# A change to a kernel

A Trainium2 kernel in raw Bass. Each change is traced through the code before it is run; then its result is given, and at the end why.

## The inputs

From the reference program:

~~~python
D_MODEL = 1024
BATCH = 1
SEQ = 256
DEPTH = 2
GRID_W = 64
N_Q_HEADS = 8
N_KV_HEADS = 2
HEAD_DIM = 64
Q_BLOCK = 128
ROPE_THETA = 10000.0
ATTN_WIDTH = N_Q_HEADS * HEAD_DIM
KV_WIDTH = N_KV_HEADS * HEAD_DIM
SGU_GROUPS = 8
SGU_WIDTH = 512
SGU_GROUP_DIM = SGU_WIDTH // SGU_GROUPS
SGU_CHUNK = 128
Q_END = ATTN_WIDTH
K_END = Q_END + KV_WIDTH
V_END = K_END + KV_WIDTH
Z_END = V_END + 2 * SGU_WIDTH
GA_END = Z_END + D_MODEL
IN_COLS = GA_END + D_MODEL
N_EXPERTS = 64
TOP_K = 8
N_GROUPS = 8
TOPK_GROUPS = 4
EXPERT_FF = 256
SHARED_FF = 256
ROUTED_SCALE = 2.5
MOE_BLOCK = 128
ALPHA = (2 * DEPTH) ** 0.25
BETA = (8 * DEPTH) ** -0.25
CTX_LEN = 256
N_MIXERS = 2
N_ATT = (DEPTH + 1) // 2
N_RWKV = DEPTH // 2
ATT_Q_HEADS = D_MODEL // HEAD_DIM
ATT_KV_HEADS = ATT_Q_HEADS // 4
ATT_GROUP = ATT_Q_HEADS // ATT_KV_HEADS
WINDOW = 128
BLOCK = 128
ROPE_BASE = 10000.0
RWKV_HEADS = D_MODEL // HEAD_DIM
DECAY_LORA = 64
ICLR_LORA = 64
GATE_LORA = 128
D_FF = 4 * D_MODEL
def setup_inputs(seed=0):
    out = dict(first_inputs(seed))
    for name, value in second_inputs(seed + 1).items():
        if name != "x":
            out[name + "_2"] = value
    return out
def setup_inputs(seed=0):
    import zlib
    import numpy as np
    out = dict(_drawn_inputs(seed))
    spreads = {}
    factors = {'q_scale': 8.0,
     'k_scale': 8.0,
     'sgu_ln_g': 8.0,
     'sgu_ln_b': 8.0,
     'b_spatial': 8.0,
     'w_branch_a': 2.785,
     'att_q_gain_2': 8.0,
     'att_k_gain_2': 8.0,
     'att_sink_2': 8.0,
     'rwkv_w1_2': 5.009,
     'rwkv_w2_2': 4.826,
     'rwkv_gn_g_2': 2.769,
     'rwkv_gn_b_2': 28.036}
    for name, (base, spread) in spreads.items():
        noise = np.random.default_rng([zlib.crc32(name.encode()), seed]).standard_normal(out[name].shape)
        drawn = base * np.exp(spread * noise) if base else spread * noise
        out[name] = jnp.asarray(drawn.astype(out[name].dtype))
    for name, factor in factors.items():
        out[name] = (out[name] * factor).astype(out[name].dtype)
    return out
~~~

## The kernel

This version passes the check below. Parts that the changes do not touch are left out, as marked.

~~~python
import math
from itertools import chain, groupby
from contextlib import ExitStack
import numpy as np
import concourse.bass as bass
from concourse import mybir
from concourse.alu_op_type import AluOpType as ALU
ACT = mybir.ActivationFunctionType
F32 = mybir.dt.float32
F32R = mybir.dt.float32r
AX = mybir.AxisListType.X
ALPHA = 4.0 ** 0.25
NRING = 5
# ... lines 14 to 34 left out
ARENA = 35144
EXPM05 = math.exp(-0.5)
class Values:
# ... lines 38 to 41 left out
    def last(self, *keys):
# ... lines 43 to 45 left out
        self.sem, self.at, self.n = sem, at, 0
# ... lines 47 to 57 left out
        self.tiles, self.of = tiles, {}
        self.restart()
    def restart(self):
        self.freed, self.turn, self.among = [() for _ in self.tiles], 0, range(8)
    def take(self, key, *freed):
        i = self.among[self.turn % len(self.among)]
        self.turn += 1
        return self.hold(i, key, *freed)
    def hold(self, i, key, *freed):
        old, self.freed[i], self.of[key] = self.freed[i], freed, self.tiles[i]
        return self.tiles[i], old
class Slots:
    def __init__(self, tiles, places, landed):
        self.places, self.tiles, self.landed, self.of, self.at = places, tiles, landed, {}, {}
        self.restart()
    def restart(self):
        self.used, self.turn, self.size = [() for _ in self.tiles], 0, NRING
    def take(self, key, used):
        i = self.turn % self.size
        self.turn = i + 1
        old, self.used[i], self.of[key], self.at[key] = self.used[i], used, self.tiles[i], self.places[i]
        return i, self.tiles[i], old
# ... lines 80 to 90 left out
        self.e, self.done = e, done
# ... lines 92 to 99 left out
class VectorSteps:
    def __init__(self, e, done):
        self.e, self.done = e, done
    def tt(self, out, a, b, op, key=None):
        self.e.wait_ge(*self.done.now())
        self.e.tensor_tensor(out, a, b, op).then_inc(*self.done(key))
    def stt(self, out, a, s, b, op0, op1, key=None):
        self.e.wait_ge(*self.done.now())
        self.e.scalar_tensor_tensor(out, a, s, b, op0, op1).then_inc(*self.done(key))
# ... lines 109 to 117 left out
    def rcp(self, out, a, key=None):
        self.e.wait_ge(*self.done.now())
        self.e.reciprocal(out, a).then_inc(*self.done(key))
# ... lines 121 to 138 left out
    def scan(self, out, a, b, key=None):
# ... lines 140 to 148 left out
    ins = None
    for i, (a, b) in enumerate(pairs):
        ins = pe.matmul(out, a, b, start=start and i == 0, stop=stop and i == len(pairs) - 1)
    return ins
def program(nc, D, out):
    ctx = ExitStack()
    with ctx:
        def sb(name, n):
            return ctx.enter_context(nc.sbuf_tensor(name, [128, n], F32))
        at = Values()
# ... lines 159 to 164 left out
        arena = sb("arena", ARENA + NRING * 2048)
# ... lines 166 to 181 left out
        flags = ctx.enter_context(nc.sbuf_tensor("flags", [128, 320], mybir.dt.int32))
        psum = Banks([ctx.enter_context(nc.psum_tensor(f"ps{i}", [128, 512], F32)) for i in range(8)])
        over_pe = signal("pe_over")
        over_act = signal("act_over")
        over_dve = signal("dve_over")
        over_landed = [signal(f"over_landed{l}") for l in range(2)]
        made = signal("pe_made")
        acted = signal("act_did")
        formed = signal("dve_did")
        filled = signal("pool_did")
        out_landed = signal("out_landed")
        tables = {name: signal("s_" + name) for name in
                  ("vecs", "cond", "ltri", "tri", "x", "router", "gate_bias_2", "gate_bias_5", "mixer", "moe", "attention",
                   "scan", "order")}
        place = [ARENA + (NRING - 1 - i) * 2048 for i in range(NRING + NEXTRA)]
        tiles = [arena[:, o:o + 2048] for o in place]
        weights = Slots(tiles, place, [signal(f"landed{i}") for i in range(NRING + NEXTRA)])
        VO = D["voff"]
        rw, rb, ltri, tri = (routing[:, i:j] for i, j in ((0, 512), (512, 576), (576, 640), (640, 832)))
        gate = [gates[:, 0:1024], gates[:, 1024:2048]]
        cr = condr[:, :].rearrange("p (k c) -> p k c", k=8)
        mv2 = mod2[:, :].rearrange("p (l v k s) -> p l v k s", l=2, v=6, k=8)
        XC = gates
        X = [XS[:, :].rearrange("p (k t) -> p k t", k=8), XC[:, :].rearrange("p (k t) -> p k t", k=8)]
        scanm = rw
        def vec(name, n=8):
            o = VO[name]
            return vecs[:, o:o + n]
        def keep_warm(pe, b, n):
            for _ in range(n):
                pe.matmul(b[:, 0:256], ident[:, :], condr[:, 0:256], start=True, stop=True)
        def carve(o, *sizes, end=ARENA):
            parts = []
            for n in sizes:
                parts.append(arena[:, o:o + n])
# ... lines 217 to 219 left out
        def load(sp, key, used, src, parts=None, also=()):
            i, tile, old = weights.take(key, [used, *also])
# ... lines 222 to 228 left out
        def freed(pe, old):
            for key in old:
                reach(pe, *at[key])
        def reach(pe, sem, n):
            if reached.get(sem, 0) < n:
                pe.wait_ge(sem, n)
                reached[sem] = n
        VECTORS = [(0, v) for v in range(6)] + [(1, v) for v in range(6)]
        FROM = (2, 8, 12)
        partial = [arena[:, ARENA - (NAHEAD + 1) * 2048 + i * 1024:ARENA - (NAHEAD + 1) * 2048 + i * 1024 + 1024] for i in range(2)]
# ... lines 239 to 247 left out
        def partial_dve(dve, do, n):
# ... lines 249 to 252 left out
            for k in (2 * q, 2 * q + 1):
# ... lines 254 to 256 left out
                else:
                    do.stt(a, src, cond[:, k:k + 1], a, ALU.mult, ALU.add, ("summed", n) if k % 2 else None)
        def sums_of_partial_pe(pe, u):
# ... lines 260 to 262 left out
            if v in (2, 5):
                for h in range(2):
                    b, old = psum.take(("mod sums", u, h), ("mod added", u, h))
                    freed(pe, old)
                    ins = pe.matmul(b[:, :], ones[:, :], a[:, h * 512:h * 512 + 512], start=True, stop=True)
            else:
                b, old = psum.take(("mod sums", u, 0), ("mod added", u, 0))
# ... lines 270 to 273 left out
        def mods_dve(dve, do, u):
            l, v = VECTORS[u]
            dve.wait_ge(*at["mod sums", u])
            if v in (2, 5):
                dve.wait_ge(*at["gate bias", l, v])
                for h in range(2):
                    dst = gate[v // 3][:, h * 512:h * 512 + 512]
                    do.tt(dst, psum.of["mod sums", u, h][:, :], dst, ALU.add, ("mod added", u, h))
            else:
                o = l * 32 + {0: 0, 1: 1, 3: 2, 4: 3}[v] * 8
                do.stt(mod1[:, o:o + 8], psum.of["mod sums", u, 0][:, 0:8], 1.0 if v in (1, 4) else 0.0,
                       vecs[:, VO[f"b_ada{l}"] + o - l * 32:VO[f"b_ada{l}"] + o - l * 32 + 8], ALU.add, ALU.add,
                       ("mod added", u, 0))
# ... lines 287 to 289 left out
        later = [[arena[:, 25120 + i * 2048 + c * 1024:26144 + i * 2048 + c * 1024] for c in range(2)] for i in range(2)]
# ... lines 291 to 299 left out
        def later_dve(dve, do, i):
            for m in range(len(LATER_AT)):
                if LATER_AT[m] == i:
# ... lines 303 to 306 left out
                    for k in (2 * q, 2 * q + 1):
                        src = piece[:, k % 2 * 1024:k % 2 * 1024 + 1024]
                        for c in range(2):
# ... lines 310 to 312 left out
                            else:
                                do.stt(a, src, f, a, ALU.mult, ALU.add, ("later summed", m) if k % 2 and c else None)
# ... lines 315 to 362 left out
        def mods(blk, l, *vs):
            return at.last(*[("mod", blk, l, v, 3) for v in vs])
# ... lines 365 to 389 left out
        def dve_pump(dve):
# ... lines 391 to 396 left out
            def closes(n, blk, l, v, q):
# ... lines 398 to 404 left out
                do.stt(mod2[:, o:o + 4].rearrange("p (c s) -> p c s", c=2), tmp, 0.0, bc(vecs[:, bo:bo + 2], 2, 2),
# ... lines 406 to 410 left out
        def turned_pe(pe, l, which, ready):
# ... lines 412 to 415 left out
            if l or which:
                keep_warm(pe, psum.of["turned", l, which, 0], 7 if which else 22)
# ... lines 418 to 474 left out
        class Heads:
# ... lines 476 to 487 left out
            def order(self):
                late, back = [], []
                def used(h, g):
# ... lines 491 to 673 left out
        def mixer_pool(pool, l):
# ... lines 675 to 677 left out
            pool.dma_start(rw, D["router_w"][l]).then_inc(*tables["router"](None, 16))
            pool.dma_start(rb, D["router_b"][l].partition_broadcast(128)).then_inc(*tables["router"](("router", l), 16))
            for dst, src in ((M.gain, D["qk_gain"][l].partition_broadcast(128)), (M.tabs, D["rope1"]),
# ... lines 681 to 684 left out
                pool.dma_start(dst, src).then_inc(*tables["mixer"](("mixer", l), 16) if dst is M.ws else tables["mixer"](None, 16))
        def gate_bias(pool, l, v):
            if l:
                ended(pool, ("mixer" if v == 2 else "moe", 0), "dve")
            pool.dma_start(gate[v // 3], D["b_gate"][l][(v // 3) * 1024:(v // 3) * 1024 + 1024].partition_broadcast(128)) \
                .then_inc(*tables[f"gate_bias_{v}"](("gate bias", l, v), 16))
# ... lines 691 to 965 left out
        def moe_pool(pool, l):
            ended(pool, ("mixer", l), "pe", "act", "dve")
            pool.dma_start(E.order, D["order"]).then_inc(*tables["order"](("order", l), 16))
            pool.dma_start(E.lg, D["ln2_g"][l].partition_broadcast(128)).then_inc(*tables["moe"](None, 16))
            pool.dma_start(E.lb, D["ln2_b"][l].partition_broadcast(128)).then_inc(*tables["moe"](("moe", l), 16))
# ... lines 971 to 995 left out
        def moe_pe(pe, l):
# ... lines 997 to 1079 left out
            for p, new, Q, ks in rounds(l):
                if new is not None:
                    ws = [[weights.of[name, l, e] for name in ("w_gate", "w_up")] for e in places_of(new)]
# ... lines 1083 to 1109 left out
                if new is not None:
# ... lines 1111 to 1116 left out
                    hidden(0, "w_gate").then_inc(*made(("gate", l, new)))
# ... lines 1118 to 1134 left out
                if new is not None:
                    hidden(1, "w_up").then_inc(*made(("up", l, new)))
# ... lines 1137 to 1183 left out
                def add(nh):
# ... lines 1185 to 1190 left out
                    ins.then_inc(*made(("added", l, p, nh)))
# ... lines 1192 to 1201 left out
        def moe_act(act, l):
# ... lines 1203 to 1212 left out
            act.wait_ge(*at["shared gate", l])
# ... lines 1214 to 1224 left out
            for p, new, Q, ks in rounds(l):
                if p >= 0:
                    act.wait_ge(*at["st out", l, p])
                    for nh in range(2):
                        act.wait_ge(*at["yd", l, p, nh])
                        if p:
                            act.wait_ge(*at["added", l, p - 1, nh])
                        do.act(E.YH[:, nh * 512:nh * 512 + 512], psum.of["yd", l, p, nh][:, :], ACT.Copy,
                               ("yh", l, p, nh), scale=E.ws[p % 2])
                if new is not None:
                    act.wait_ge(*at["up", l, new])
# ... lines 1236 to 1254 left out
        def moe_dve(dve, l):
# ... lines 1256 to 1266 left out
            both = E.HX[:, 512:768].rearrange("p (g r c) -> p g r c", g=16, r=2)
# ... lines 1268 to 1318 left out
            dve.wait_ge(*at["order", l])
# ... lines 1320 to 1348 left out
            for p, new, Q, ks in rounds(l):
# ... lines 1350 to 1377 left out
                if new == SHARE:
                    dve.wait_ge(*at["shared a", l])
                    dve.wait_ge(*at["shared up", l])
# ... lines 1381 to 1397 left out
            dve.wait_ge(*at["added", l, NR - 1, 0])
            gated(0, 0)
            dve.wait_ge(*at["added", l, NR - 1, 1])
# ... lines 1401 to 1442 left out
        def eighths_act(act, do, key, l, which, streams, m, added):
            for k in range(8):
                act.wait_ge(*at[*added, k])
# ... lines 1446 to 1611 left out
        def b_heads():
            return Heads("att", [1] * 16 + [2] * 16,
# ... lines 1614 to 1618 left out
                         lambda G: B.ov[:, G % 2 * 4:G % 2 * 4 + 4, B.first(8 * G) * 256:B.first(8 * G) * 256 + 256], B.mk, B.sk,
                         lambda h: 0 if h in OUT_AT else 1)
        def attention_pool(pool):
            ended(pool, ("moe", 1), "pe")
            pool.dma_start(B.gain, D["gain2"].partition_broadcast(128)).then_inc(*tables["attention"](None, 16))
            pool.dma_start(B.tabs, D["rope2"]).then_inc(*tables["attention"](None, 16))
            pool.dma_start(B.mask, D["mask"]).then_inc(*tables["attention"](None, 16))
            pool.dma_start(B.sk, D["sink"].partition_broadcast(128)).then_inc(*tables["attention"]("attention", 16))
# ... lines 1627 to 1643 left out
        def turning_pe(pe, s, src, warm=0):
            sv = src.rearrange("p (t n) -> p t n", t=2)
            for k2 in range(4):
                b, old = psum.take(("columns", s, k2), ("columns out", s, k2))
                freed(pe, old)
                if k2 == 0 and warm:
                    keep_warm(pe, b, warm)
# ... lines 1651 to 1657 left out
        def attention_pe(pe, pump):
# ... lines 1659 to 1688 left out
            keep_warm(pe, b, 6)
            for a in (6, 7):
                reach(pe, *at["qkT 2 out", a])
            def projected(mt, s, *done):
                w = weights.of["w_o", mt // 2].rearrange("p (k c) -> p k c", k=8)
                reach(pe, *at["w_o", mt // 2])
                b, old = psum.take(("attended", mt, s), ("attention added", mt, *done))
# ... lines 1696 to 1699 left out
            def context_out(h):
                if h in OUT_AT:
                    for G in range(2):
                        for i in range(2):
                            reach(pe, *at["att", "back out", G, i])
                    projected(h - OUT_AT[0], 1, "context")
            attend_pe(pe, pump, b_heads(), context_out)
            for G in range(4):
                for i in range(2):
                    reach(pe, *at["att", "back out", G, i])
# ... lines 1710 to 1739 left out
        def attention_dve(dve, pump):
# ... lines 1741 to 1761 left out
            for i, t in BLOCKS:
# ... lines 1763 to 1777 left out
                do.rcp(ss, ss)
# ... lines 1779 to 1785 left out
            def context_added(h):
                mt = h - OUT_AT[0] - 1
                if 0 <= mt < 8:
                    x = X[1][:, mt, :]
                    dve.wait_ge(*at["attended", mt, 1])
                    do.stt(x, psum.of["attended", mt, 1][:, 0:256], mv2[:, 0, 2, mt, 1:2], x, ALU.mult, ALU.add,
                           ("attention added", mt, "context"))
            attend_dve(dve, pump, b_heads(), context_added)
            for mt in range(8):
                dve.wait_ge(*at["attended", mt, 0])
                add_gated(do, 0, 0, mt, psum.of["attended", mt, 0], 1, ("attention added", mt))
            end("attention", "dve", formed)
        class ScanMemory:
            def __init__(self):
                r, k_, kk, b_, sg0, sg1, vT, z0, z1, self.cs, self.bo, self.kvec = carve(
                    0, *[2048] * 7, 512, 512, 1088, 128, 8)
                self.base = 7 * 2048 + 1024 + 1088 + 128 + 8
# ... lines 1803 to 1805 left out
                xg, xx, aT, mixa, mixb, mixc, kd, lo0, lo1, s0, s1, self.rows, self.R1 = carve(
                    self.base, *[2048] * 7, *[256] * 4, 512, 256)
                mixv, self.AB = carve(self.base + 18480 - 2048, 2048, 16)
                self.xx, self.aT, self.xg = v8(xx), v8(aT), v8(xg)
                self.mixed = v8(mixa), v8(mixb), v8(mixc), v8(mixv)
                self.sq = self.r, self.mixed[0]
                self.Rs = stage[:, 256:512], self.R1
                self.h, self.shift = X[1], (self.r, self.xx)
                self.low = lo0, lo1
                self.Y = self.sg
                self.kd = v8(kd)
                self.SG = s0, s1
                self.rec, self.mix0 = v8(tiles[3]), v8(tiles[4])
                self.G = [self.r, v8(tiles[4])]
# ... lines 1820 to 1825 stand in the diff
        class ScanBuffers:
            def __init__(self, d):
                (AR, BK, C, Ep, pc, GB, GK, GL0, GL1, Xn, Xt, Y, BN, KN, VN) = carve(
                    R.base + d * 9240, 1024, 1024, 512, 520, 16, 1024, 1024, *[512] * 8)
                self.AR, self.BK, self.GB, self.GK = (
                    a.rearrange("p (a e t) -> p a e t", a=8, e=2) for a in (AR, BK, GB, GK))
                self.GL = [v8(GL0), v8(GL1)]
                self.Xn, self.Xt, self.Y, self.C = (v8(a) for a in (Xn, Xt, Y, C))
                self.BKN, self.VU = [v8(BN), v8(KN)], [v8(VN), self.C]
                self.T, self.U1 = self.GL[0], self.Xn
# ... lines 1836 to 1843 left out
        def rwkv_pool(pool):
            ended(pool, ("mlp", 0), "pe", "act", "dve")
            pool.dma_start(R.cs, D["scan_c"]).then_inc(*tables["scan"](None, 16))
            pool.dma_start(R.bo, D["blockones"]).then_inc(*tables["scan"](None, 16))
            pool.dma_start(tri[:, 0:160], D["heads"]).then_inc(*tables["scan"]("scan", 16))
            pool.wait_ge(*at["scan"])
# ... lines 1850 to 1862 left out
        def features_sp(sp, s):
# ... lines 1864 to 1869 left out
            load(sp, ("a2", s), ("up a", s, 0, 3), D["a2"])
            load(sp, ("w1", s), ("low w", s), D["w1"])
            load(sp, ("w2", s), ("up w", s, 1, 3), D["w2"])
            if s == 0:
                for d in range(2):
                    load(sp, ("g1", d), ("gate low", d), D["g1"][d])
                    load(sp, ("g2", d), ("gate up", d, 3), D["g2"][d])
# ... lines 1877 to 1895 left out
        def features_pe(pe, s):
# ... lines 1897 to 1899 left out
            def lora(name, src, m, n, low, nd):
# ... lines 1901 to 1908 left out
                if name == "w":
                    b, old = psum.take(("up w", s, 0, 0), ("up w out", s, 0, 1))
                    freed(pe, old)
                    keep_warm(pe, b, 2)
                reach(pe, *at["low " + name + " out", s])
                for d in range(nd):
                    for q in range(4):
                        if (name, d, q) != ("w", 0, 0):
                            b, old = psum.take(("up " + name, s, d, q), ("up " + name + " out", s, d, 2 * q + 1))
# ... lines 1918 to 1922 left out
                        ins.then_inc(*made(("up " + name, s, d, q)))
# ... lines 1924 to 1927 left out
            reach(pe, *at["scan"])
# ... lines 1929 to 1934 left out
            for d in lora("w", R.mixed[2], 3, 128, R.low[0], 2):
                if d == 0:
                    spread_pe(pe, ("kk", s), R.rows, ("kk inverse", s), 0 if s else 7)
            if s == 0:
                for d in range(2):
                    w = weights.of["g1", d][:, 0:1024].rearrange("p (k c) -> p k c", k=8)
                    b, old = psum.take(("gate low", d), ("gate low out", d))
# ... lines 1942 to 1944 left out
                    group(pe, b[:, 0:256], [(w[:, k, :], R.xg[:, k, :]) for k in range(8)]).then_inc(*made(("gate low", d)))
                for d in range(2):
                    w = weights.of["g2", d]
                    reach(pe, *at["g2", d])
                    reach(pe, *at["gate low out", d])
                    for q in range(4):
                        b, old = psum.take(("gate up", d, q), ("gate up out", d, q))
# ... lines 1952 to 1956 left out
                        ins.then_inc(*made(("gate up", d, q)))
            end(("features", s), "pe", made)
        def head_sum(pe, b, k, src):
            j = 32 * (k % 4)
            return pe.matmul(b[j:j + 32, k // 4 * 256:k // 4 * 256 + 256], tri[:, 0:32], src[:, k, :], start=True, stop=True)
        def spread_pe(pe, key, rows, ready, warm=0):
            for j in range(4):
                _, old = psum.take((key, "spread", j), (key, "spread out", j))
                freed(pe, old)
            keep_warm(pe, psum.of[key, "spread", 0], warm)
            reach(pe, *at[ready])
            for h in range(2):
                for j in range(4):
                    ins = pe.matmul(psum.of[key, "spread", j][:, h * 256:h * 256 + 256], tri[32 * j:32 * j + 32, 32:160],
                                    rows[32 * j:32 * j + 32, h * 256:h * 256 + 256], start=True, stop=True)
                    if h:
                        ins.then_inc(*made((key, "spread", j)))
        def spread_dve(dve, do, key, dst, done=None):
            for j in range(4):
                dve.wait_ge(*at[key, "spread", j])
                do.tt(dst[:, j:8:4, :], dst[:, j:8:4, :], psum.of[key, "spread", j][:, :].rearrange("p (c t) -> p c t", c=2),
                      ALU.mult, (key, "spread out", j))
        def sums_pe(pe, key, src, ready):
            reach(pe, *at["scan"])
# ... lines 1981 to 1987 left out
        def features_act(act, s, before):
            do, key = ScalarSteps(act, acted), ("scan", s)
            if s == 1:
                eighths_act(act, do, key, 1, 0, [1], R, ("mlp added", 0, 1))
# ... lines 1992 to 1998 left out
            def lora(name, n, func, low, bias_of, outs):
                act.wait_ge(*at["low " + name, s])
                do.act(low[0:n, :], psum.of["low " + name, s][0:n, 0:256], func, ("low " + name + " out", s))
                for d, dst in enumerate(outs):
                    for q in range(4):
                        act.wait_ge(*at["up " + name, s, d, q])
                        for c in range(2):
                            mt = 2 * q + c
                            do.act(dst[:, mt, :], psum.of["up " + name, s, d, q][:, c * 256:c * 256 + 256], ACT.Sigmoid,
                                   ("up " + name + " out", s, d, mt), bias=bias_of(d)[:, mt:mt + 1])
            wide(1, R.k, range(4))
            lora("a", 64, ACT.Copy, R.low[1], lambda d: vec("a0"), [R.aT])
            act.wait_ge(*at["kk sums", s])
            do.act(R.rows, psum.of["kk sums", s][:, :], ACT.Sqrt, ("kk root", s))
            lora("w", 128, ACT.Tanh, R.low[0], lambda d: vec(f"w0_{d}"), R.sg)
            if s == 0:
                for d in range(2):
                    act.wait_ge(*at["gate low", d])
                    do.act(R.SG[d], psum.of["gate low", d][:, 0:256], ACT.Sigmoid, ("gate low out", d))
                for d in range(2):
                    for q in range(4):
                        act.wait_ge(*at["gate up", d, q])
                        do.cp(R.G[d][:, 2 * q:2 * q + 2, :], halves_of(("gate up", d, q)), ("gate up out", d, q))
# ... lines 2022 to 2030 left out
        def decays_dve(dve, s, d):
            do, sg = VectorSteps(dve, formed), R.sg[d].rearrange("p k t -> p (k t)")
            dve.wait_ge(*at["up w out", s, d, 7])
            for q in range(4):
                f = slice(q * 512, q * 512 + 512)
                do.scan(sg[:, f], scanm, sg[:, f])
                yield
        def shift_dve(do, s):
# ... lines 2039 to 2042 left out
            do.stt(xx, xx, 0.5, h, ALU.mult, ALU.subtract, ("shifted", s))
        def mix(do, s, m, dst):
            mu = vec(f"mu{m}")
            m = {0: 0, 1: 3, 2: 1, 3: 2, 4: 4, 5: 5}[m]
            for k in range(8):
                do.stt(dst[:, k, :], R.shift[s][:, k, :], mu[:, k:k + 1], R.h[:, k, :], ALU.mult, ALU.add, ("mix", s, m, k))
# ... lines 2049 to 2051 left out
        def context_dve(dve, do):
            do.ts(R.kvec, vec("k_a"), -1.0, 1.0, ALU.mult, ALU.add)
# ... lines 2054 to 2057 left out
            eighths_dve(dve, do, ("scan", 1), 1, 0, [1], R)
            dve.wait_ge(*at[("scan", 1), "normed", 1, 7])
            shift_dve(do, 1)
            mixtures(do, 1)
        def features_dve(dve, s, before):
            do, key = VectorSteps(dve, formed), ("scan", s)
# ... lines 2064 to 2081 left out
            for h in range(2):
                f = slice(4 * h, 4 * h + 4)
                dve.wait_ge(*at["up a out", s, 0, 4 * h + 3])
# ... lines 2085 to 2105 left out
        def steps(s, d):
            order = list(chunks(d))
# ... lines 2108 to 2121 left out
        def scan_pe(pe, s, d):
# ... lines 2123 to 2159 left out
            def read(y, G, away):
# ... lines 2161 to 2183 left out
            for j, c, z, _ in steps(s, d):
# ... lines 2185 to 2218 left out
                for lev in range(1, 5):
# ... lines 2220 to 2224 left out
                    if (s, d, j) == (0, 0, 3):
# ... lines 2226 to 2231 left out
                        ins.then_inc(*made(("bonus", lev - 1)))
# ... lines 2233 to 2260 left out
                last, = alternate(by_state(t))
                last.then_inc(*made(key("t")))
# ... lines 2263 to 2266 left out
                last, = alternate(heads(b, m.Xt, m.T, cross=True))
                last.then_inc(*made(key("u1")))
# ... lines 2269 to 2272 left out
                last, = alternate(heads(b, m.GL[1], m.U1, cross=True))
                last.then_inc(*made(key("w")))
                yield
                if s == 0:
                    y = two_banks("y")
                    last, = alternate(read(y, m.GK, False))
                    last.then_inc(*made(key("y values")))
                b = bank(key("u"), key("u out", 0), key("u out", 1))
                reach(pe, *at[key("w out")])
                last, = alternate(heads(b, m.Xt, m.T, cross=True))
                last.then_inc(*made(key("u")))
                if s == 0:
                    reach(pe, *at[key("y values")])
                    last, = alternate(read_state(y))
                    last.then_inc(*made(key("y state")))
# ... lines 2288 to 2292 left out
                last, = alternate(to_state(dz))
                last.then_inc(*made(key("dz")))
                if s == 0:
                    reach(pe, *at[key("y state")])
                    last, = alternate(read(y, m.GB, True))
                    last.then_inc(*made(key("y")))
                yield
        def scan_act(act, s, d):
# ... lines 2301 to 2308 left out
            def decays(j, c):
# ... lines 2310 to 2312 left out
                if d:
                    act.wait_ge(*at["from the end", s, d, c])
# ... lines 2315 to 2323 left out
            for j, c, _, after in steps(s, d):
# ... lines 2325 to 2335 left out
                for lev in range(1, 5):
# ... lines 2337 to 2341 left out
                    if lev == 4:
# ... lines 2343 to 2345 left out
                        for h, o in enumerate((slice(0, 64), slice(64, 128))):
# ... lines 2347 to 2364 left out
                if s == 0:
                    act.wait_ge(*at[key("y")])
                    for h in range(2):
                        do.cp(R.Y[d][:, 4 * h:4 * h + 4, c * 64:c * 64 + 64], half_of(key("y", h)), key("y out", h))
                    if (d, j) == (0, 3):
                        act.wait_ge(*at["bonus", "out", 3])
                        for k in range(8):
                            do.act(R.bonus[:, k, :], R.bonus[:, k, :], ACT.Identity, "bonus done" if k == 7 else None,
                                   bias=vec("gn_b")[:, k:k + 1])
                yield
        def scan_dve(dve, s, d):
# ... lines 2376 to 2378 left out
            def from_the_end(c):
                sums = R.sg[d][:, :, c * 64:c * 64 + 64]
                do.tt(m.Ep[:, :, 1:65], bc(sums[:, :, 63], 2, 64), sums, ALU.subtract)
                do.cp(m.Ep[:, :, 0], sums[:, :, 63], ("from the end", s, d, c))
            def scaled(j, c):
                t = slice(c * 64, c * 64 + 64)
# ... lines 2385 to 2387 left out
                do.stt(m.AR[:, :, 0, :], R.kk[:, :, t], -1.0, m.after, ALU.mult, ALU.mult, ("ar", s, d, c) if s else None)
                if s == 0:
                    do.tt(m.AR[:, :, 1, :], R.rec[:, :, t], m.until, ALU.mult, ("ar", s, d, c))
            dve.wait_ge(*at["scan"])
            if d == 0:
                do.ms(m.Ep[:, :, 0:1], 1.0)
            for j, c, z, after in steps(s, d):
# ... lines 2395 to 2423 left out
                for lev in range(1, 5):
                    dve.wait_ge(*at[key("ax", lev)])
                    do.tt(m.Y, bank(key("ax", lev)), bc(m.I, 1, 8), ALU.add, key("ax out", lev))
# ... lines 2427 to 2429 left out
                    if (s, d, j) == (0, 0, 3):
                        q = lev - 1
                        dve.wait_ge(*at["wide out", 0, 2, 3])
                        dve.wait_ge(*at["bonus", q])
                        do.tt(R.bonus[:, 2 * q:2 * q + 2, :], R.vT[:, 2 * q:2 * q + 2, :],
                              psum.of["bonus", q][:, :].rearrange("p (c t) -> p c t", c=2), ALU.mult, ("bonus", "out", q))
# ... lines 2436 to 2452 left out
        def scan_pool(pool, s, d):
            do, m = VectorSteps(pool, filled), SB[d]
            def grown(j, c):
                t = slice(c * 64, c * 64 + 64)
                if j:
                    pool.wait_ge(*at["bkn", s, d, chunks(d)[j - 1], 1])
                pool.wait_ge(*at["inverse", s, d, c])
                do.tt(m.BK[:, :, 0, :], R.b[:, :, t], m.C, ALU.mult, ("b", s, d, c))
                do.tt(m.BK[:, :, 1, :], R.k[:, :, t], m.C, ALU.mult, ("k", s, d, c))
            for j, c, z, after in steps(s, d):
# ... lines 2463 to 2473 left out
                for lev in range(1, 5):
# ... lines 2475 to 2479 left out
                    if (s, d, j) == (0, 0, 1):
                        pool.wait_ge(*at["gate low", 1])
                        do.tt(R.bonus[:, 2 * lev - 2:2 * lev, :], R.rec[:, 2 * lev - 2:2 * lev, :], R.k[:, 2 * lev - 2:2 * lev, :],
# ... lines 2483 to 2489 left out
        def with_ahead(scan, ahead):
            for _ in scan:
                next(ahead, None)
                yield
        def idle(n):
            for _ in range(n):
                yield
        AHEAD = ("scan", 0)
        def ahead_pe(pe):
            yield from idle(5)
            norm_pe(pe, AHEAD, 0, R.sq[0])
            yield from idle(28)
# ... lines 2502 to 2514 left out
        def ahead_act(act):
            do, ab = ScalarSteps(act, acted), R.AB[:, 0:8]
            for q in range(4):
                f = slice(2 * q, 2 * q + 2)
                do.act(R.sq[0][:, f, :], X[0][:, f, :], ACT.Square, (AHEAD, "squared", 0) if q == 3 else None)
                yield
            yield from idle(2)
            norm_root(act, do, AHEAD, 0, R.Rs[0])
            yield from idle(4)
# ... lines 2524 to 2527 left out
            yield from idle(21)
# ... lines 2529 to 2534 left out
        def ahead_dve(dve):
            do, ab = VectorSteps(dve, formed), R.AB[:, 0:8]
            h, xx = R.h, R.shift[0]
            yield from idle(7)
            do.stt(ab, mv2[:, 1, 1, :, 0], 1.0, vec("n1g1"), ALU.add, ALU.mult)
            dve.wait_ge(*at[AHEAD, "root", 0])
            for t in (slice(0, 128), slice(128, 256)):
                do.rcp(R.Rs[0][:, t], R.Rs[0][:, t])
                yield
            for q in range(4):
                f = slice(2 * q, 2 * q + 2)
# ... lines 2546 to 2549 left out
            yield from idle(2)
            for q in range(4):
                f = slice(2 * q, 2 * q + 2)
# ... lines 2553 to 2558 left out
            for q in range(4):
                f = slice(2 * q, 2 * q + 2)
                do.stt(xx[:, f, :], xx[:, f, :], 0.5, h[:, f, :], ALU.mult, ALU.subtract, ("shifted", 0) if q == 3 else None)
                yield
            for k in range(8):
                do.stt(R.mix0[:, k, :], xx[:, k, :], vec("mu0")[:, k:k + 1], h[:, k, :], ALU.mult, ALU.add, ("mix", 0, 0, k))
                yield
        def read_pe(pe, d):
            sums_pe(pe, ("mean", d), R.Y[d], ("y out", 0, d, chunks(d)[-1], 1))
            yield
            b, old = psum.take(("var sums", d), ("var root", d))
            freed(pe, old)
            for k in range(8):
                if k % 2 == 0:
                    reach(pe, *at["square", d, k // 2])
# ... lines 2574 to 2581 stand in the diff
                act.wait_ge(*at[("mean", d), "out", q])
                do.act(R.tq[d][:, 2 * q:2 * q + 2, :], R.Y[d][:, 2 * q:2 * q + 2, :], ACT.Square, ("square", d, q))
            yield
# ... lines 2585 to 2591 stand in the diff
                dve.wait_ge(*at[("mean", d), q])
                do.stt(Yd[:, 2 * q:2 * q + 2, :], psum.of[("mean", d), q][:, :].rearrange("p (c t) -> p c t", c=2), -1.0 / 64,
# ... lines 2594 to 2613 stand in the diff
        def rwkv_pe(pe):
            for s in (1, 0):
                features_pe(pe, s)
                in_turn(s, *(chain(scan_pe(pe, s, d), read_pe(pe, d)) if s == 0 else with_ahead(scan_pe(pe, s, d), ahead_pe(pe) if d == 0 else iter(()))
# ... lines 2618 to 2636 stand in the diff
            for s, before in ((1, ("mlp", 0)), (0, ("scan", 1))):
                features_act(act, s, before)
                ended(act, ("features", s), "pe", "dve")
                ways = [chain(scan_act(act, s, d), read_act(act, d)) if s == 0 else
                        with_ahead(scan_act(act, s, d), ahead_act(act) if d == 0 else iter(())) for d in range(2)]
                in_turn(s, *ways, between(values_act(act, s), ways[1], 5))
                end(("scan", s), "act", acted)
            end("read out", "act", acted)
        def rwkv_dve(dve):
            do = VectorSteps(dve, formed)
            for s, before in ((1, ("mlp", 0)), (0, ("scan", 1))):
                features_dve(dve, s, before)
                ended(dve, ("features", s), "pe", "act")
                ways = [chain(scan_dve(dve, s, d), read_dve(dve, d)) if s == 0 else
# ... lines 2651 to 2659 stand in the diff
            end("read out", "dve", formed)
        out_tmp = carve(0, 2048)[0].rearrange("p (t n) -> p t n", t=2)
        def last_pe(pe):
            reach(pe, *at["end", ("mlp", 1), "dve"])
            for k2 in range(4):
                b, old = psum.take(("rows", k2), ("rows out", k2))
                freed(pe, old)
                for t in range(2):
                    for kk in range(2):
                        k = 2 * k2 + kk
# ... lines 2670 to 2676 left out
        def sync(sp):
            sp.dma_start(vecs[:, :], D["vecs"]).then_inc(*tables["vecs"]("vecs", 16))
            sp.dma_start(cond[:, :], D["cond"]).then_inc(*tables["cond"]("cond", 16))
# ... lines 2680 to 2702 left out
        def scalar(act):
# ... lines 2704 to 2713 left out
            mlp_act(act, 1, 1, "read out")
# ... lines 2715 to 2717 left out
        def vector(dve):
# ... lines 2719 to 2737 left out
            mlp_dve(dve, pump, 1, 1, "read out")
# ... lines 2739 to 2743 left out
        def pool(gp):
            gp.memset(ident[:, :], 0.0).then_inc(*filled("zeros"))
            gp.wait_ge(*at["zeros"])
            gp.affine_select(out=ident[:, :], in_=ident[:, :], compare_op=ALU.not_equal, fill=1.0, base=0,
                             pattern=[[-1, 128]], channel_multiplier=1).then_inc(*filled("ident"))
            gp.dma_start(ltri, D["ltri"].partition_broadcast(128)).then_inc(*tables["ltri"]("ltri", 16))
            gp.dma_start(tri, D["tri"]).then_inc(*tables["tri"]("tri", 16))
            gp.dma_start(XS[:, :].rearrange("p (t n) -> p t n", t=2), D["x"].rearrange("(t p) n -> p t n", p=128)) \
                .then_inc(*tables["x"]("x", 16))
# ... lines 2753 to 2763 left out
        weights.fresh = None
        for engine in (sync, tensor, scalar, vector, pool):
            engine(rehearsal)
        at.counting = False
# ... lines 2768 to 2787 left out
def both(a, f):
    return np.stack([f(a[l]) for l in range(a.shape[0])])
def layout(I):
    I = {k: np.asarray(v) for k, v in I.items()}
    A = {}
# ... lines 2793 to 2818 left out
    put("gn_g", vs(I["rwkv_gn_g_2"][0]))
# ... lines 2820 to 2829 left out
    A["w_ada"] = both(I["w_ada"], ada_one)
    A["b_gate"] = np.stack([np.concatenate([I["b_ada"][l].reshape(6, 1024)[2], I["b_ada"][l].reshape(6, 1024)[5]]) for l in range(2)])
    A["w_in"] = both(I["w_in"], cols_i)
# ... lines 2833 to 2835 left out
    A["w_sp"] = both(I["w_spatial"], lambda w: np.ascontiguousarray(w.transpose(2, 0, 1)).reshape(128, 1024))
    A["w_ba"] = both(I["w_branch_a"], lambda w: cols_s(w, 512))
    A["w_bb"] = both(I["w_branch_b"], lambda w: cols_s(w, 512))
    A["w_out"] = both(I["w_out"], cols_s)
# ... lines 2840 to 2848 left out
    A["tri"] = np.concatenate([np.triu(np.ones((128, 128))), np.tile(np.arange(64.0), (128, 1))], 1).astype(np.float32)
    order = np.zeros((128, 353), np.float32)
    later = sorted(range(len(FIRST), 64), key=lambda e: (-CAPS[e], e))
    order[:, list(range(len(FIRST))) + later] = np.arange(64)
    bias = 63.0 - np.arange(64)
    bias[list(FIRST)] = 2.0 ** 20 * (len(FIRST) - np.arange(len(FIRST)))
    order[:, 64:128] = bias
    order[:, 128:192] = np.array(CAPS) + 0.5
    order[:, 192:320] = np.arange(128) + 1
    order[0:64, 320], order[0:64, 321:353] = bias, np.arange(64)[:, None]
    A["order"] = order
# ... lines 2860 to 2869 left out
def layout2(I):
    A = {}
# ... lines 2872 to 2879 left out
    A["mlp1"] = both(I["mlp_w1_2"], cols_s)
    A["mlp2"] = both(I["mlp_w2_2"], lambda w: np.ascontiguousarray(
        w.reshape(2, 16, 128, 8, 128).transpose(3, 0, 2, 1, 4)).reshape(8, 2, 128, 2048))
    A["w_rkv"] = both(I["rwkv_w_rkv_2"][0], cols_s)
# ... lines 2884 to 2888 left out
    A["g1"] = both(I["rwkv_g1_2"][0], lambda w: cols_s(w, 128)[0])
    A["g2"] = I["rwkv_g2_2"][0]
    A["rw_o"] = cols_s(I["rwkv_w_o_2"][0])
# ... lines 2892 to 2906 left out
    up, inc = (i[:, None] < i[None, :]).astype(np.float32), (i[:, None] <= i[None, :]).astype(np.float32)
# ... lines 2908 to 2922 left out
    D, given = {}, {}
    for name, a in arrays.items():
        D[name] = nc.dram_tensor("in_" + name, a.shape, F32, kind="ExternalInput").ap()
# ... lines 2926 to 2931 left out
~~~

## The check

Each version is built for the chip and then run in the instruction-level simulator with its race detector on. The run must end, and the outputs must be finite and agree with the reference within bounds. A version can fail by a data race, a semaphore race, a deadlock, NaN or inf, wrong values, a read of memory that it has not written, or a refusal by the build. The simulator fills memory that was never written with NaN and refuses most reads of bytes that still belong to an earlier tile. The race detector takes semaphore waits and drains, with what follows from them, as order. Queue order serves between TensorE's matmuls and transposes, except in the row-tile case below; on another engine it does not order a compute instruction's write after an earlier compute instruction's read, whatever the distance. It also counts as data races, when nothing orders them, two engines on one PSUM bank and 32-partition quadrant, reads included; two matmuls from different row tiles of one tiling mode into one bank and quadrant; and two Pool instructions in which different Q7 cores both read or both write the same 16 partitions, the cores being counted from each operand's start partition. A wait on an engine's compute instruction covers its earlier compute instructions. Most reads of SBUF or PSUM bytes last written under another tensor's name are refused, padding included.

## Change 1, to the kernel above

~~~diff
--- before.py
+++ after.py
@@ -1820,6 +1820,7 @@
                 self.tq, self.var = zip(*[carve(self.base + d * 9240, 2048, 512) for d in range(2)])
                 self.tq = [v8(a) for a in self.tq]
                 self.bonus = X[1]
+                self.last = arena[:, self.base + 3096:self.base + 5144]
             def dst_of(self, s, k):
                 return self.h[:, k, :]
         R = ScanMemory()
@@ -2574,8 +2575,19 @@
                 ins = head_sum(pe, b, k, R.tq[d])
             ins.then_inc(*made(("var sums", d)))
             yield
-            spread_pe(pe, ("var", d), R.var[d], ("var inverse", d), 8 * d)
-            yield
+            for h in range(2):
+                for j in range(4):
+                    b, old = psum.take(("var", d, h, j), ("var out", d, h, j))
+                    freed(pe, old)
+                if d and h == 0:
+                    keep_warm(pe, b, 8)
+                reach(pe, *at["var inverse", d, h])
+                for j in range(4):
+                    pe.matmul(psum.of["var", d, h, j][:, 0:256], tri[32 * j:32 * j + 32, 32:160],
+                              R.var[d][32 * j:32 * j + 32, h * 256:h * 256 + 256], start=True, stop=True) \
+                        .then_inc(*made(("var", d, h, j)))
+                yield
+                yield
         def read_act(act, d):
             do = ScalarSteps(act, acted)
             for q in range(4):
@@ -2585,7 +2597,7 @@
             act.wait_ge(*at["var sums", d])
             do.act(R.var[d], psum.of["var sums", d][:, :], ACT.Sqrt, ("var root", d), bias=epsg[:, 0:1], scale=1.0 / 64)
             yield
-            yield
+            yield from idle(4)
         def read_dve(dve, d):
             do, Yd = VectorSteps(dve, formed), R.Y[d]
             for q in range(4):
@@ -2594,20 +2606,31 @@
                        Yd[:, 2 * q:2 * q + 2, :], ALU.mult, ALU.add, (("mean", d), "out", q))
             yield
             dve.wait_ge(*at["var root", d])
-            do.rcp(R.var[d], R.var[d], ("var inverse", d))
-            yield
-            spread_dve(dve, do, ("var", d), Yd)
-            dve.wait_ge(*at["bonus done"])
-            for k in range(8):
-                do.stt(Yd[:, k, :], Yd[:, k, :], vec("gn_g")[:, k:k + 1], R.bonus[:, k, :], ALU.mult, ALU.add)
-            dve.wait_ge(*at["gate up out", d, 3])
-            do.tt(Yd, Yd, R.G[d], ALU.mult, ("gate used", d))
-            yield
+            for h in range(2):
+                f = slice(256 * h, 256 * h + 256)
+                do.rcp(R.var[d][:, f], R.var[d][:, f], ("var inverse", d, h))
+                yield
+                for q in (2 * h, 2 * h + 1):
+                    f = slice(2 * q, 2 * q + 2)
+                    for k in (2 * q, 2 * q + 1):
+                        dve.wait_ge(*at["var", d, h, k % 4])
+                        do.tt(Yd[:, k, :], Yd[:, k, :], psum.of["var", d, h, k % 4][:, 0:256], ALU.mult, ("var out", d, h, k % 4))
+                    dve.wait_ge(*at["bonus done"])
+                    for k in (2 * q, 2 * q + 1):
+                        do.stt(Yd[:, k, :], Yd[:, k, :], vec("gn_g")[:, k:k + 1], R.bonus[:, k, :], ALU.mult, ALU.add)
+                    dve.wait_ge(*at["gate up out", d, q])
+                    do.tt(Yd[:, f, :], Yd[:, f, :], R.G[d][:, f, :], ALU.mult, ("gate used", d) if q == 3 else None)
+                    if d:
+                        do.tt(R.Y[0][:, f, :], R.Y[0][:, f, :], Yd[:, f, :], ALU.add, ("both", q))
+                    if q % 2:
+                        yield
         def rwkv_sp(sp):
             features_sp(sp, 1)
             features_sp(sp, 0)
-            for i in range(4):
+            for i in range(3):
                 load(sp, ("rw_o", i), ("read out", 2 * i + 1), D["rw_o"][i])
+            sp.wait_ge(*at["gate used", 0])
+            sp.dma_start(R.last, D["rw_o"][3]).then_inc(*tables["scan"](("rw_o", 3), 16))
             weights.size = NRING
             for d in range(2):
                 weights.used[3 + d] = [("gate used", 1)]
@@ -2618,19 +2641,21 @@
                              for d in range(2)),
                         wide_pe(pe, s, 2, R.mixed[3]))
                 end(("scan", s), "pe", made)
-            for i in range(4):
-                w = weights.of["rw_o", i].rearrange("p (k c) -> p k c", k=8)
-                reach(pe, *at["rw_o", i])
-                for c in range(2):
-                    b, old = psum.take(("read out", 2 * i + c), ("read out added", 2 * i + c))
-                    freed(pe, old)
-                    if i == c == 0:
-                        keep_warm(pe, b, 10)
-                    for k in range(8):
-                        if i == c == 0 and k % 2 == 0:
-                            reach(pe, *at["both", k // 2])
-                        ins = pe.matmul(b[:, 0:256], w[:, k, c * 128:c * 128 + 128], R.Y[0][:, k, :], start=k == 0, stop=k == 7)
-                    ins.then_inc(*made(("read out", 2 * i + c)))
+            for mt in range(8):
+                b, old = psum.take(("read out", mt), ("read out added", mt))
+                freed(pe, old)
+            ws = [(R.last if i == 3 else weights.of["rw_o", i]).rearrange("p (k c) -> p k c", k=8) for i in range(4)]
+            for q in range(4):
+                reach(pe, *at["both", q])
+                for mt in range(8):
+                    i, c = mt // 2, mt % 2
+                    if q == c == 0:
+                        reach(pe, *at["rw_o", i])
+                    for k in (2 * q, 2 * q + 1):
+                        ins = pe.matmul(psum.of["read out", mt][:, 0:256], ws[i][:, k, c * 128:c * 128 + 128], R.Y[0][:, k, :],
+                                        start=k == 0, stop=k == 7)
+                    if q == 3:
+                        ins.then_inc(*made(("read out", mt)))
             end("read out", "pe", made)
         def rwkv_act(act):
             do = ScalarSteps(act, acted)
@@ -2651,9 +2676,6 @@
                         with_ahead(scan_dve(dve, s, d), ahead_dve(dve) if d == 0 else iter(())) for d in range(2)]
                 in_turn(s, *ways, chain(decays_dve(dve, s, 1), opening(ways[1], 3)))
                 end(("scan", s), "dve", formed)
-            for q in range(4):
-                f = slice(2 * q, 2 * q + 2)
-                do.tt(R.Y[0][:, f, :], R.Y[0][:, f, :], R.Y[1][:, f, :], ALU.add, ("both", q))
             for mt in range(8):
                 dve.wait_ge(*at["read out", mt])
                 add_gated(do, 1, 0, mt, psum.of["read out", mt], 1, ("read out added", mt))
~~~

### Trace

**1. The hunks in order.**
- `ScanMemory`: `self.last = arena[:, base+3096:base+5144]`, 2048 columns.
- `read_pe`: `spread_pe` becomes two halves `h`, four banks each, keys `("var", d, h, j)`, with a keep-warm in the last bank taken.
- `read_act`: one trailing yield becomes `idle(4)`.
- `read_dve`: reciprocal, scaling, affine and gate go by halves. For d=1 each q also adds into `R.Y[0]` and marks `("both", q)`.
- `rwkv_sp`: three ring loads instead of four. `rw_o[3]` goes to `R.last` after `gate used 0`, on the `scan` semaphore.
- `rwkv_pe`: eight banks open at once, q outer and mt inner.
- `rwkv_dve`: the old `both` loop is gone.

**2. Bytes of `R.last`.** `base` = 14336+1024+1088+128+8 = 16584, so `last` is columns 19680 to 21728. In `ScanBuffers(0)` the offsets are AR 0, BK 1024, C 2048, Ep 2560, pc 3080, GB 3096, GK 4120, GL0 5144. `last` is therefore exactly GB+GK of d=0. `tq[0]` and `var[0]` cover base..base+2560, and d=1's buffers start at base+9240. `Y[0]` is sg0, at 8192. There is no overlap with anything the read-out of either direction uses.

**3. Does the DMA overwrite GB or GK while something still reads them?** SP waits on `at["gate used", 0]`. That DVE instruction follows `var root`, which follows the variance sums, then `square`, `mean out` and the PE mean sums. Those reach `("y out", 0, 0, last chunk, 1)`, and the ACT copy waited on `key("y")`, whose matmuls are `read(y, m.GB, True)`, the final printed reader. The GK read, `y values`, is earlier on PE and a wait covers it. d=1 uses `SB[1]`. Closed by that chain.

**4. Can the `scan` semaphore be met wrongly?** `rwkv_pool` gives 16+16+16, and `"scan"` is the value after the third. The new key is one 16 higher. The printed waiters of `"scan"` (Pool after its own DMAs, PE in features, DVE at the head of each scan) come before `gate used 0` or take part in its chain. For the new wait all sixteen increments must arrive, and the Trainium skill's page on DMA says that only the full count means landed. Nothing else is in flight on this semaphore, since Pool's loads were waited for. `D["rw_o"][3]` is a `cols_s` block of [128, 2048], which matches. The copy itself is legal for an SP queue: SBUF destination, no cast.

**5. Ring slots.** `("rw_o", i)` for i=0..2 is released by `("read out", 2*i+1)`, still made for every mt. With the new PE order all four blocks are needed before `read out 0` completes. Had block 3 stayed in a three-slot ring it would wait on `read out 1`, and PE would wait on block 3. It is outside the ring, so that cycle is absent. Lines that set the size to three are left out, but `weights.used[3 + d]` implies it. Later loads wait on read-outs 1, 3, 5 or `gate used 1`, none of which needs those loads.

**6. `var` mapping.** `head_sum` puts k at rows 32*(k%4), columns k//4*256. New: bank `(d,h,j)` takes rows 32j, columns h*256, so it holds k = 4h+j. DVE for q in (2h, 2h+1) reads `k % 4` of half h: h=0 gives k=0..3, h=1 gives 4..7. Correct. The reciprocal of half 1 writes columns 256:512, while PE's half 0 reads 0:256, which is disjoint. `var sums` is read only by the ACT root.

**7. Yield order and deadlock.** Slots per direction:
- PE: 0 mean, 1 var sums, 2 H0, 3 none, 4 H1, 5 none.
- ACT: 0 squares, 1 root, then idle.
- DVE: 0 mean out, 1 rcp0, 2 work0, 3 rcp1, 4 work1.

H0 needs rcp0 (slot 1), work0 needs H0 (2), H1 needs rcp1 (3), work1 needs H1 (4). Every PE need lies in an earlier slot, and DVE needs PE in the same slot or earlier. PE and ACT yield six times, DVE five. The difference falls after the last work, where no instruction is left. If a direction owns only four banks, H1's takes wait on `("var out", d, 0, j)`, made in work0 before rcp1, so no cycle forms.

**8. Keep-warm then var in one bank.** `b` is the bank of j=3. Eight full-array matmuls write `b[:, 0:256]`, then the j=3 matmul from rows 96..127 writes it with `start=True`. Is that two row tiles on one bank? The first uses all 128 rows and the other a 32-row tile, so they are not two different row tiles of one tiling mode. The tile also lies within the rows of the full one, and the Trainium skill's page on TensorE says that matmuls start and complete in program order. The four var matmuls each have their own bank. Closes, with slight doubt about how strictly the detector treats the mode change.

**9. The `both` adds.** For d=1, q: `R.Y[0][:, f, :] += Yd[:, f, :]`. It needs direction 0's scaling of f finished. `do.tt` first waits on `done.now()`, so every DVE instruction issued earlier is complete. Issue order depends on `in_turn`, left out; ways are listed d=0 first with equal work, so d=0's slot t is issued first unless d=1 is advanced past it. `opening(ways[1], 3)` is also unseen; it follows d=1's decays, which fits a later start. Readers of `R.Y[0]` (PE mean sums, ACT squares) ended before `var root 0`. PE reads f only after `("both", q)`, and the next add touches other k.

**10. Gate and bonus.** `gate up out` is now waited per q, and `halves_of` copies fill exactly k=2q, 2q+1 of `R.G[d]`. `bonus done` is waited before use. `gate used` is marked at q=3 after all gate reads, so slots 3 and 4 are released no earlier than the last use.

**11. Read-out accumulation.** Eight takes with `among` as `range(8)` give eight different banks. Each bank has k=0 with `start`, k=1..6 neither, k=7 `stop`: interleaved, but one group per bank, so no `has_written` clear crosses groups. `freed(pe, old)` waits for the last `var out` values, none of which needs a read-out. If `among` were left narrowed the read-out would break, since a second take of a bank would wait on `read out added`; the line restoring it is not printed. `reach` of `rw_o` i falls at q=0, c=0, mt=0,2,4,6, before first use. `read out` mt is made on its k=7 matmul, and DVE waits for it before `add_gated`, so PE and DVE never share a bank.

**12. Following MLP.** `read out added 0` may now come while PE still reads `R.last` for mt 6 and 7. Whether the MLP's first ACT writes touch columns 19680..21728 depends on lines left out. `mlp_act(..., "read out")` passes the phase name, but nothing printed shows a conflict.

**13. Weighing.** No fault follows from the printed lines. The riskiest new access is the DMA into GB+GK, closed by the wait on `gate used 0` and its chain back to `key("y")`. What remains is unseen: the MLP's use of those columns, bank rotation after `in_turn`, and the order of the two directions. The forecast is that the version passes.

Verdict before the run: it passes the check (chance of passing: 77 in 100).

### Result

The version deadlocked.

~~~text
DeadlockException: Deadlock detected!
simulate(): machine quiescent with 5 timeline(s) still parked — deadlock:
  Core 0: PE waits for SP, SP waits for PE.
  The program has branches, so an instruction said to be still to come may never run.
  Core 0: PE is stuck at I-22542 (EventSemaphore, just before kernel.py:1962): s_scan (Sem121) is 48 and must be >= 64. SP I-6344 (DMACopy, kernel.py:2633) would add 16, but comes 26 instructions after I-6292, where SP is stuck.
  Core 0: SP is stuck at I-6292 (DMACopy, kernel.py:228): pe_made (Sem105) is 1052 and must be >= 1054. PE I-22550 (Matmult, kernel.py:1962) would add 1, but comes 8 instructions after I-22542, where PE is stuck; 562 more instructions would add to it.
  Core 0: DVE is stuck at I-46018 (EventSemaphore, just before kernel.py:112): act_did (Sem106) is 663 and must be >= 664. ACT I-39014 (Activation, kernel.py:95) would add 1, but comes 2 instructions after I-39013, where ACT is stuck; 461 more instructions would add to it.
  Core 0: PL is stuck at I-47562 (EventSemaphore, just before kernel.py:105): s_scan (Sem121) is 48 and must be >= 64. SP I-6344 (DMACopy, kernel.py:2633) would add 16, but comes 26 instructions after I-6292, where SP is stuck.
  Core 0: ACT is stuck at I-39013 (EventSemaphore, just before kernel.py:95): pe_made (Sem105) is 1052 and must be >= 1053. PE I-22550 (Matmult, kernel.py:1962) would add 1, but comes 8 instructions after I-22542, where PE is stuck; 562 more instructions would add to it.
~~~

## Trying a fix

PE and Pool wait for `s_scan` >= 64, but it stands at 48: all three loads of `rwkv_pool` have landed. The missing 16 belong to SP's DMA into `R.last`, 26 instructions behind a load that needs PE's `pe_made` 1054; ACT and DVE wait behind PE. The printed rehearsal runs `sync` before `pool`, so counting on the shared `tables["scan"]` likely gives `("rw_o", 3)` 16 and Pool's loads 32, 48 and 64. Step 4 assumed the opposite order. The change's `tables["scan"](("rw_o", 3), 16)` sets it off; PE's wait for `rw_o` 3 would likewise be met by Pool's first load. The late DMA needs a semaphore of its own, which corrects both counts; reordering the rehearsal would disturb every count. No other printed table signal mixes SP and Pool.

~~~diff
--- before.py
+++ after.py
@@ -193,5 +193,5 @@
         tables = {name: signal("s_" + name) for name in
                   ("vecs", "cond", "ltri", "tri", "x", "router", "gate_bias_2", "gate_bias_5", "mixer", "moe", "attention",
-                   "scan", "order")}
+                   "scan", "order", "rw_o")}
         place = [ARENA + (NRING - 1 - i) * 2048 for i in range(NRING + NEXTRA)]
         tiles = [arena[:, o:o + 2048] for o in place]
@@ -2631,5 +2631,5 @@
                 load(sp, ("rw_o", i), ("read out", 2 * i + 1), D["rw_o"][i])
             sp.wait_ge(*at["gate used", 0])
-            sp.dma_start(R.last, D["rw_o"][3]).then_inc(*tables["scan"](("rw_o", 3), 16))
+            sp.dma_start(R.last, D["rw_o"][3]).then_inc(*tables["rw_o"](("rw_o", 3), 16))
             weights.size = NRING
             for d in range(2):
~~~

With its own semaphore, the late load is met at 16 and `"scan"` returns to 48, so the cycle between PE and SP opens. One more semaphore fits: `s_scan` is number 121 of the 256 on the core, of which some are reserved. The deadlock struck before the read-out ran, so a fault there may still be hidden: the order of the two directions in `in_turn`, the bank rotation, or the MLP's use of the columns of `R.last`. Those rest on left-out lines, and passing remains likelier. Chance of passing: 77 in 100.

The patched version passed the check.

The passing run shows the separate semaphore cures the deadlock and keeps the whole change; the patched version was not run on a chip. It adds no order beyond the change's own wait of PE for that load. "would likewise be met by Pool's first load" is wrong: `reach` would emit no wait. "would disturb every count" is also false: a signal that one engine alone increments keeps its counts. How a signal counts was a marked guess at left-out lines; the message's wait for 64, with Pool's 48 landed and only SP's 16 still to come, bears it out.

## Why change 1 failed

The rule comes from the code's rehearsal: where two engines increment one signal, a key's value follows the order of the rehearsal loop, not the order at run time. Before the change only Pool incremented `scan`, so the two orders agreed. A signal of its own also restores PE's wait before `R.last`, which `reach` would have dropped. The wait values are in the program, so a chip would hang too (not run).

The trace in hindsight. Step 4 went wrong: "`rwkv_pool` gives 16+16+16, and `"scan"` is the value after the third. The new key is one 16 higher." It numbered the values in execution order, although the printed rehearsal loop runs `sync` first and `pool` last.

The same step noted that the waiters of `"scan"` come before `gate used 0` or take part in its chain. With the right numbers that remark describes a cycle; the reported one closes earlier, at a ring load on which SP is stuck before it reaches that wait.

Its sentence "For the new wait all sixteen increments must arrive" is false of the failing version as well. In `reach`, `if reached.get(sem, 0) < n` drops a wait for 16 once PE has taken the larger `scan` value.

Step 3 looked only for overwritten readers, and steps 5 and 7 looked for cycles only among slots, banks and yields. Step 13's "No fault follows from the printed lines" does not hold, since the rehearsal loop and the changed DMA line are both printed. Its claim that the wait on `gate used 0` protects GB and GK is not the error, and the patched version keeps that wait. The offsets in step 2 and the yield counts in step 7 recount correctly.

To carry over. When a change adds an increment from a second engine to a shared counted semaphore, work out every key's value in the order in which the builder counts the engines. Then check that earlier waits do not now need the new increment, and that a wait helper with a cache still emits the new wait.
